# A change to a kernel

A Trainium2 kernel in Tile. Each change is traced through the code before it is run; then its result is given, and at the end why.

## The inputs

From the reference program:

~~~python
D_MODEL = 1024
BATCH = 1
SEQ = 256
DEPTH = 1
MIX_WIDTH = D_MODEL
HGRN_WIDTH = MIX_WIDTH // 2
HGRN_HEADS = 4
HGRN_HEAD_DIM = HGRN_WIDTH // HGRN_HEADS
HGRN_CHUNK = 64
POOL_WIDTH = MIX_WIDTH - HGRN_WIDTH
POOL_WINDOWS = (2, 4, 8, 16)
POOL_GROUP = POOL_WIDTH // len(POOL_WINDOWS)
IN_PROJ_WIDTH = 4 * HGRN_WIDTH + POOL_WIDTH
N_MEM = 256
XATTN_HEADS = 4
XATTN_HEAD_DIM = D_MODEL // XATTN_HEADS
N_EXPERTS = 32
TOP_K = 4
D_EXPERT = D_MODEL
SWIGLU_LIMIT = 7.0
SWIGLU_ALPHA = 1.702
MOE_BLOCK = 256
DEEPNORM_ALPHA = (2.0 * DEPTH) ** 0.25
DEEPNORM_BETA = (8.0 * DEPTH) ** -0.25
LN_EPS = 1e-5
RMS_EPS = 1e-6
kernel_name = "hgrn2_pool_memxattn_moe_deepnorm"
_drawn_inputs = setup_inputs
def setup_inputs(seed: int = 0) -> dict:
    key = jax.random.key(seed)
    ks = jax.random.split(key, 24)
    f32 = jnp.float32
    nrm = lambda k, shape, s: jax.random.normal(k, shape, f32) * s
    L, D, E, F = DEPTH, D_MODEL, N_EXPERTS, D_EXPERT
    return {
        "x": nrm(ks[0], (BATCH, SEQ, D), 1.0),
        "mem": nrm(ks[1], (BATCH, N_MEM, D), 1.0),
        "w_in": nrm(ks[2], (L, D, IN_PROJ_WIDTH), D ** -0.5),
        "lb_logits": nrm(ks[3], (L + 1, HGRN_WIDTH), 1.0),
        "hgrn_norm_w": 1.0 + nrm(ks[4], (L, HGRN_WIDTH), 0.02),
        "w_pool": nrm(ks[5], (L, len(POOL_WINDOWS), POOL_GROUP, POOL_GROUP), POOL_GROUP ** -0.5),
        "pool_scale": 1.0 + nrm(ks[6], (L, POOL_WIDTH), 0.1),
        "w_out": nrm(ks[7], (L, MIX_WIDTH, D), MIX_WIDTH ** -0.5 * DEEPNORM_BETA),
        "ln1_w": 1.0 + nrm(ks[8], (L, D), 0.02),
        "ln1_b": nrm(ks[9], (L, D), 0.02),
        "w_xq": nrm(ks[10], (L, D, D), D ** -0.5),
        "w_xk": nrm(ks[11], (L, D, D), D ** -0.5),
        "w_xv": nrm(ks[12], (L, D, D), D ** -0.5 * DEEPNORM_BETA),
        "w_xo": nrm(ks[13], (L, D, D), D ** -0.5 * DEEPNORM_BETA),
        "ln2_w": 1.0 + nrm(ks[14], (L, D), 0.02),
        "ln2_b": nrm(ks[15], (L, D), 0.02),
        "w_router": nrm(ks[16], (L, D, E), D ** -0.5),
        "b_router": nrm(ks[17], (L, E), 0.01),
        "w1": nrm(ks[18], (L, E, D, 2 * F), D ** -0.5),
        "b1": nrm(ks[19], (L, E, 2 * F), 0.02),
        "w2": nrm(ks[20], (L, E, F, D), F ** -0.5 * DEEPNORM_BETA),
        "b2": nrm(ks[21], (L, E, D), 0.02),
        "ln3_w": 1.0 + nrm(ks[22], (L, D), 0.02),
        "ln3_b": nrm(ks[23], (L, D), 0.02),
    }
def setup_inputs(seed=0):
    import zlib
    import numpy as np
    out = dict(_drawn_inputs(seed))
    spreads = {}
    factors = {'hgrn_norm_w': 3.66,
     'b_router': 3.906,
     'b1': 8.0,
     'b2': 6.47,
     'ln3_w': 2.827,
     'ln3_b': 2.91}
    for name, (base, spread) in spreads.items():
        noise = np.random.default_rng([zlib.crc32(name.encode()), seed]).standard_normal(out[name].shape)
        drawn = base * np.exp(spread * noise) if base else spread * noise
        out[name] = __import__('jax').numpy.asarray(drawn.astype(out[name].dtype))
    for name, factor in factors.items():
        out[name] = (out[name] * factor).astype(out[name].dtype)
    return out
~~~

## The kernel

This version passes the check below. Parts that the changes do not touch are left out, as marked.

~~~python
from contextlib import ExitStack
import concourse.bass as bass
import concourse.tile as tile
from concourse import mybir
from concourse._compat import with_exitstack
F32 = mybir.dt.float32
F32R = mybir.dt.float32r
BF16 = mybir.dt.bfloat16
I32 = mybir.dt.int32
U32 = mybir.dt.uint32
AF = mybir.ActivationFunctionType
ALU = mybir.AluOpType
AX = mybir.AxisListType
T, D, HD = 256, 1024, 128
NE, FE, CAP = 32, 1024, 64
XH = 4
ALPHA = 2.0 ** 0.25
# ... lines 18 to 89 stand in the diff
        return self
    def __call__(self, *args, **kwargs):
        return self
    def __getitem__(self, item):
        return self
    def __enter__(self):
        return self
# ... lines 97 to 107 stand in the diff
         b_router, w1, b1, w2, b2, ln3_w, ln3_b, out):
    nc = tc.nc
    V, S, G, PE = nc.vector, nc.scalar, nc.gpsimd, nc.tensor
    cst = ctx.enter_context(tc.tile_pool(name="cst", bufs=1))
    sm = ctx.enter_context(tc.tile_pool(name="sm", bufs=2))
    pe_pool = ctx.enter_context(tc.tile_pool(name="pick", bufs=1))
    pp = ctx.enter_context(tc.tile_pool(name="psum", bufs=8, space=bass.MemoryType.PSUM))
    count, box = [0], {"last_load": Blank()}
    def bank(shape=(128, 512)):
        count[0] += 1
        full = pp.tile([128, 512], F32, name=f"ps{count[0]}", tag="ps")
        if tuple(shape) == (128, 512):
            return full
        if len(shape) == 3:
            return full.rearrange("p (a b) -> p a b", a=shape[1])
        return full[: shape[0], : shape[1]]
    def dma(src):
        return lambda t: nc.sync.dma_start(out=t, in_=src)
    def wide(w, c0, c1, k0, k1):
        return w[0].rearrange("(k p) n -> p k n", p=128)[:, k0:k1, c0:c1]
    def last_w2(src):
        def go(t):
            box["last_load"] = nc.sync.dma_start(out=t, in_=src)
        return go
    def ln_src(w, b):
        def go(t):
            nc.sync.dma_start(out=t[:, 0, :], in_=w[0:1, :].to_broadcast([128, D]))
            nc.sync.dma_start(out=t[:, 1, :], in_=b[0:1, :].to_broadcast([128, D]))
        return go
    def halves(src):
        def go(t):
            n = t.shape[1] // 2
# ... lines 140 to 156 stand in the diff
            for n in range(4):
                r0 = row + 32 * (n % 2)
                nc.sync.dma_start(out=t[r0:r0 + 32, n // 2, :], in_=b1[0, :, 512 * n:512 * n + 512])
    def last_xv(src):
        def go(t):
            dma(src)(t)
            small_matrices()
        return go
    def last_f(src):
        def go(t):
            halves(src)(t)
            small_vectors()
        return go
    ring.load("x", [128, 2, D], halves(x[0].rearrange("(c p) d -> p c d", p=128)))
    ring.load("mem", [128, 2, D], dma(mem[0].rearrange("(c p) d -> p c d", p=128)))
    blocks = ("q", "f", "i", "g", "p", "xq0", "xq1")
    for b, name in enumerate(blocks[:5]):
        for j in range(2):
            src = wide(w_in, 512 * b, 512 * b + 512, 4 * j, 4 * j + 4)
            ring.load((name, j), [128, 4, 512], (dma if name != "f" else halves if j == 0 else last_f)(src))
    for name, w in (("xk", w_xk), ("xv", w_xv), ("out", w_out), ("xo", w_xo)):
        for j in range(4):
            src = wide(w, 0, D, 2 * j, 2 * j + 2)
            ring.load((name, j), [128, 2, D], last_xv(src) if (name, j) == ("xv", 3) else dma(src))
    for b in range(2):
        for j in range(2):
            ring.load((f"xq{b}", j), [128, 4, 512], dma(wide(w_xq, 512 * b, 512 * b + 512, 4 * j, 4 * j + 4)))
    ring.load("wpl", [128, 4, 128], dma(w_pool[0].rearrange("g c d -> c g d")))
# ... lines 185 to 197 stand in the diff
    xt = ring.take("x")
    ones = cst.tile([128, 128], BF16, name="ones")
    G.memset(ones, 1.0)
    mt_ = ring.get([128, 2048], I32)
    mf_ = mt_.bitcast(F32)
    tiny = mt_[:, 256:512].rearrange("p (l t) -> p l t", t=32)
# ... lines 204 to 206 left out
    G.iota(idx, pattern=[[1, 128]], base=0, channel_multiplier=0)
    pidx = cst.tile([128, 1], I32, name="pidx")
    G.iota(pidx, pattern=[[0, 1]], base=0, channel_multiplier=1)
    full = mf_[:, 1664:1792]
    V.tensor_copy(out=full, in_=idx)
    fidx = cst.tile([128, CAP + 1], F32, name="fidx")
    V.tensor_copy(out=fidx, in_=full[:, :CAP + 1])
    fp = cst.tile([128, 1], F32, name="fp")
    V.tensor_copy(out=fp, in_=pidx)
    ident = cst.tile([128, 128], F32, name="ident")
    V.tensor_scalar(out=ident, in0=full, scalar1=fp, scalar2=None, op0=ALU.is_equal)
    one1 = ident[0:1, 0:1].to_broadcast([1, 128])
    mhalf = cst.tile([128, 4], F32, name="mhalf")
    G.memset(mhalf, -0.5)
    slot1 = fidx[:, 1:CAP + 1]
    upper = cst.tile([128, 128], BF16, name="upper")
    def warm(n):
        ps = bank((128, 128))
        for _ in range(n):
            tc.keep_in_program_order(PE.matmul(ps, ones, ones, start=True, stop=True))
    def pow_half(o, i, n):
        G.tensor_tensor(out=o, in0=i, in1=mhalf[:, :n], op=ALU.pow)
    def level_mask(dst, l, src, cols, n):
        same, half = mt_[:, 768:768 + n], mt_[:, 1024:1024 + n]
        V.tensor_scalar(out=same, in0=src, scalar1=l, scalar2=None, op0=ALU.logical_shift_right)
        V.tensor_scalar(out=same, in0=same, scalar1=1, scalar2=None, op0=ALU.is_equal)
        V.tensor_scalar(out=half, in0=cols, scalar1=l, scalar2=1, op0=ALU.logical_shift_right, op1=ALU.bitwise_and)
        V.tensor_tensor(out=dst, in0=same, in1=half, op=ALU.mult)
# ... lines 235 to 246 left out
    class Operand:
        def __init__(self, parts, tiles=None):
            self.parts, self.tiles = parts, tiles or parts
        def __getitem__(self, item):
            return Operand([p[item] for p in self.parts])
        def put(self):
            ring.put(*self.tiles)
    class Halves:
        def __init__(self, shape):
            self.shape, self.half = shape, [None, None]
        def __getitem__(self, b):
            if self.half[b] is None:
                t = ring.get([128, 2] + self.shape, F32R)
                self.half[b] = Operand([t[:, 0], t[:, 1]], [t])
            return self.half[b]
        def put(self, *which):
            for b in which or (0, 1):
                self.half[b].put()
    class Features(Halves):
        def __init__(self):
            super().__init__([4, T])
        def __getitem__(self, item):
# ... lines 269 to 271 left out
            if isinstance(k, slice):
                b, k = k.start // 4, slice(k.start % 4, k.start % 4 + k.stop - k.start)
# ... lines 274 to 276 left out
    def product(ps, lhs, rhs, start, stop):
        a, b = lhs.parts, rhs.parts
        PE.matmul(ps, a[0], b[0], start=start, stop=False)
        PE.matmul(ps, a[0], b[1], start=False, stop=False)
        PE.matmul(ps, a[1], b[0], start=False, stop=stop)
    def in_order(ins):
        return tc.keep_in_program_order(ins)
    def store(dst, ps, pin=False):
        i = S.copy(out=dst.parts[0], in_=ps)
        if pin:
            in_order(i)
        i = V.tensor_tensor(out=dst.parts[1], in0=ps, in1=dst.parts[0].bitcast(F32), op=ALU.subtract)
        if pin:
            in_order(i)
    ready = {}
    follows = {}
    for seq in (["f", "q"], ["i", "g", "p", "xk", "xv"], ["out", "xq0", "xq1", "xo"]):
        keys = [(name, j) for name in seq for j in range(2 if name in blocks else 4)]
        for a, b in zip(keys, keys[1:]):
            follows[a] = b
    def prepare(key, pin=False):
        if key is None or key in ready:
# ... lines 299 to 305 stand in the diff
            if pin:
# ... lines 307 to 313 stand in the diff
        return ready[key]
    def projection(name, src, groups, consume, feature, phases=1):
        nt = 2 if name in blocks else 4
        kp = 8 // nt
        n = len({g[0] for g in groups})
        for ph in range(phases):
            mine = [g for g in groups if g[0] * phases // n == ph]
            ps = {}
            for j in range(nt):
                w = weight((name, j))
                for b, *_ in mine:
# ... lines 325 to 329 left out
                for i, ((b, first, last, place, cols, toks), q) in enumerate(steps):
                    k = kp * j + q
                    lhs, rhs = (w[:, q, cols], src[:, k, toks]) if feature else (src[:, k, toks], w[:, q, cols])
                    product(place(ps[b]), lhs, rhs, k == 0 and first, k == 7 and last)
                    if i % kp == kp - 1:
                        yield kp * (0.32 if feature else 0.64)
                if ph == phases - 1:
                    ready.pop((name, j)).put()
            for b in sorted(ps):
                consume(b, ps[b])
    def feature_major(name, src, consume):
        nf = 4 if name in blocks else 8
        groups = [(h // 2, h % 2 == 0, h % 2 == 1, (lambda h: lambda ps: ps[:, 256 * (h % 2):256 * (h % 2) + 256])(h),
                   slice(128 * h, 128 * h + 128), slice(0, T)) for h in range(nf)]
        return projection(name, src, groups, consume, True)
    def token_major(name, src, consume, phases=1):
        nn = 1 if name in blocks else 2
        groups = [(nn * c + n, True, True, lambda ps: ps, slice(512 * n, 512 * n + 512), slice(128 * c, 128 * c + 128))
                  for c in range(2) for n in range(nn)]
        return projection(name, src, groups, lambda i, ps: consume(i // nn, i % nn, ps), False, phases)
    def run(gen):
        for _ in gen:
            pass
    side, finished = [], set()
    def fill(us):
        while us > 0 and side:
            try:
                us -= next(side[0][1])
            except StopIteration:
                finished.add(side.pop(0)[0])
    def finish(name):
        while name not in finished:
            fill(0.01)
    def transposed(src, dst, c, pin=False):
        for j in range(2):
            ps = bank((128, 4, 128))
            for k in range(4):
                PE.transpose(ps[:, k, :], src[:, c, 128 * (4 * j + k):128 * (4 * j + k) + 128], ident)
            store(dst[:, 4 * j:4 * j + 4, 128 * c:128 * c + 128], ps, pin)
            yield 0.4
    xT = Features()
    warm(26)
    run(transposed(xt, xT, 0, True))
    rest = transposed(xt, xT, 1, True)
# ... lines 374 to 376 left out
    warm(12)
    prepare(("f", 1), True)
    with tc.issue_after(box["split"].ins):
        constants()
    vecT = cst.tile([128, 32], F32, name="vecT")
    lb = cst.tile([128, 4], F32, name="lb")
# ... lines 383 to 389 stand in the diff
        V.tensor_tensor(out=lmx, in0=vecT[:, 0:4], in1=vecT[:, 4:8], op=ALU.max)
        for r in range(2):
            V.tensor_tensor(out=le[:, r, :], in0=vecT[:, 4 * r:4 * r + 4], in1=lmx, op=ALU.subtract)
        S.activation(out=le, in_=le, func=AF.Exp)
        lsum = sm.tile([128, 4], F32, name="lsum")
        V.tensor_tensor(out=lsum, in0=le[:, 0, :], in1=le[:, 1, :], op=ALU.add)
# ... lines 396 to 398 left out
    kq = ring.get([128, 2, 4, T])
    ks, qp = kq[:, 0], kq[:, 1]
    raw = ring.get([128, 2, 4, T])
# ... lines 402 to 412 left out
    def take_q(a, ps):
        z = ps.rearrange("p (h t) -> p h t", h=2)
        S.copy(out=qr[:, 2 * a:2 * a + 2, :], in_=z)
# ... lines 416 to 418 left out
    sc = ring.get([128, 2, 4, 2, 128])
    scT = sc[:, 0]
    val = sc[:, 1].rearrange("p a b c -> p (a b c)").rearrange("p (c v) -> p c v", c=2)
    fb = ring.get([128, 2, 1024])
    gate = fb[:, 1].rearrange("p (c v) -> p c v", c=2)
    G.memset(scT, 0.0)
    mixT = Features()
    def take_gate(c, n, ps):
        S.activation(out=gate[:, c, :], in_=ps, func=AF.Sigmoid)
        V.tensor_tensor(out=gate[:, c, :], in0=gate[:, c, :], in1=ps, op=ALU.mult)
    def values():
        yield from token_major("i", xT, lambda c, n, ps: S.copy(out=val[:, c, :], in_=ps))
# ... lines 431 to 496 left out
        ps = bank((128, 4, 128))
# ... lines 498 to 506 left out
        ps = bank((128, 4, 128))
# ... lines 508 to 524 left out
        ps = small_scores(a, ks, qr)
# ... lines 526 to 556 left out
    ps = bank((128, 4, 128))
    for h in range(4):
        PE.matmul(ps[:, h, :], ks[:, h, 0:128], qp[:, h, 128:256], start=True, stop=True)
    S.copy(out=sxT, in_=ps)
# ... lines 561 to 565 left out
    for c in range(2):
        ps = bank((128, 4, 128))
# ... lines 568 to 578 left out
        ops.append((ps, rr))
    for c, (ps, rr) in enumerate(ops):
        for h in range(4):
            vv = slice(128 * h, 128 * h + 128)
            V.scalar_tensor_tensor(out=rec[:, c, vv], in0=ps[:, h, :], scalar=rr[:, h:h + 1], in1=gate[:, c, vv],
                                   op0=ALU.mult, op1=ALU.mult)
    fill(9)
    for a in range(2):
        ps = bank((128, 4, 128))
        for h in range(2):
            for c in range(2):
                hh = 2 * a + h
                PE.transpose(ps[:, 2 * h + c, :], rec[:, c, 128 * hh:128 * hh + 128], ident)
        for h in range(2):
            hh = 2 * a + h
            store_scaled(mixT[:, hh, :], ps[:, 2 * h:2 * h + 2, :].rearrange("p a b -> p (a b)"), vecT[:, 8 + hh:9 + hh])
    fill(2)
    finish("xk")
    fill(9)
    ring.put(mt_, kq, sc, fb, sx)
    def add_residual(dst, src, c, n, ps, st):
        nn = slice(512 * n, 512 * n + 512)
# ... lines 601 to 611 left out
        mean, rd = scale
        in_order(V.scalar_tensor_tensor(out=dst, in0=src, scalar=mean, in1=w, op0=ALU.subtract, op1=ALU.mult))
        V.scalar_tensor_tensor(out=dst, in0=dst, scalar=rd, in1=b, op0=ALU.mult, op1=ALU.add)
    def center(r, c, st):
        mean, rd = scale_of(st)
# ... lines 617 to 625 stand in the diff
            else:
                in_order(S.activation(out=dst[:, q, :], in_=ps[:, q, :], func=AF.Identity, scale=w, bias=b))
    def sublayer(name, src, res, norm, flip, early=None, gap=None, first=None):
        st = [sm.tile([128, 2, 6], F32, name="st") for _ in range(2)]
        w = {}
# ... lines 631 to 634 left out
        ps = [[bank(), bank()], [bank(), bank()]]
        for j in range(2):
# ... lines 637 to 640 left out
            ready.pop((name, j)).put()
            if first:
                first(j)
        src.put(0)
# ... lines 645 to 654 left out
        for j in range(2, 4):
            ready.pop((name, j)).put()
# ... lines 657 to 661 left out
        src.put(1)
# ... lines 663 to 689 left out
        S.copy(out=b1s, in_=raw)
# ... lines 691 to 696 left out
        ps = bank((128, 2, 256))
# ... lines 698 to 712 left out
    def attend_out(c, a):
        pt = bank((128, 4, 128))
# ... lines 715 to 719 left out
        ps = bank((128, 2, 256))
# ... lines 721 to 761 left out
        ps = bank((128, NE))
        in_order(PE.matmul(ps, one1, brow, start=True, stop=False))
# ... lines 764 to 768 left out
        in_order(V.max(out=mx, in_=ps))
        mi = sm.tile([128, 8], U32, name="mi")
        in_order(V.max_index(out=mi, in_max=mx, in_values=ps))
        oh = pe_pool.tile([128, 4, NE], F32, name="oh", tag="pT", bufs=2)
        in_order(V.tensor_tensor(out=oh, in0=fidx[:, :NE].unsqueeze(1).to_broadcast([128, 4, NE]),
                                 in1=mi[:, 0:4].unsqueeze(2).to_broadcast([128, 4, NE]), op=ALU.is_equal))
# ... lines 775 to 777 left out
    def rank(c):
        rk = bank((128, NE))
        in_order(PE.matmul(rk, upper, selb[:, c, :], start=True, stop=c == 0))
        if c == 1:
            in_order(PE.matmul(rk, ones, selb[:, 0, :], start=False, stop=True))
        in_order(V.scalar_tensor_tensor(out=rm[:, c, :], in0=rk, scalar=1.0, in1=selb[:, c, :], op0=ALU.add,
                                        op1=ALU.mult))
# ... lines 785 to 795 left out
    def b2_src(t):
        for row, half, src in ((0, 0, b2[0]), (NE, 0, ln2_b), (64, 0, ln2_w), (96, 0, ln3_w), (96, 1, ln3_b)):
            nc.sync.dma_start(out=t[row:row + src.shape[0], half, :], in_=src)
    ring.load("b2", [128, 2, D], b2_src)
    def bias(ps, n, bias_of, start=True):
        in_order(PE.matmul(ps, bias_of(n), b1s[:, n // 2], start=start, stop=False))
    def biased(bias_of):
        ps = [bank() for _ in range(4)]
# ... lines 804 to 806 left out
    def selector(parts):
        sel = pe_pool.tile([128, 2, 2, CAP], F32R, name="sel", tag="sel")
        a, b = [p.unsqueeze(3).to_broadcast([128, 2, 2, CAP]) for p in parts]
        in_order(V.tensor_tensor(out=sel, in0=a, in1=b, op=ALU.add))
        return lambda n: sel[:, n % 2].rearrange("p s m -> p (s m)")
    def static_bias(i):
        rows = ident.rearrange("p (r q e) -> p r q e", r=2, q=2)
        return selector([rows[:, r, :, 2 * i:2 * i + 2] for r in range(2)])
    def flip_z(c):
        if c == 0:
            box["x2T"] = ring.get([128, 8, T])
        x2T = box["x2T"]
# ... lines 819 to 825 stand in the diff
        warm(16)
        lg.append(logits(0))
    sublayer("xo", oT, xt, center, flip_z, early=first_logits, gap=lambda: choose(0, lg[0]),
             first=later_heads)
    z2 = xt
    warm(24)
    def overflow():
        cps = bank((128, NE))
        for c in range(2):
            in_order(PE.matmul(cps, ones, selb[:, c, :], start=c == 0, stop=c == 1))
        cmax = cst.tile([128, 1], F32, name="cmax")
        in_order(V.reduce_max(out=cmax, in_=cps, axis=AX.X))
        in_order(V.tensor_scalar(out=cmax, in0=cmax, scalar1=float(CAP), scalar2=float(NP), op0=ALU.is_gt, op1=ALU.mult))
        trips = cst.tile([128, 1], I32, name="trips")
        in_order(V.tensor_copy(out=trips, in_=cmax))
        return trips
    def add_to_sum(yacc, scratch):
        b2t = box["b2t"] = ring.take("b2")
# ... lines 844 to 847 left out
        ps = bank((NE, 256))
        for c in range(2):
            in_order(PE.transpose(ps[:, 128 * c:128 * c + 128], gsel[:, c, :], ident))
        in_order(S.copy(out=gT[0:NE], in_=ps.rearrange("p (c t) -> p c t", c=2)))
        for n in range(2):
            nn = slice(512 * n, 512 * n + 512)
            wps = bank()
            in_order(PE.matmul(wps, alphas[64:65, :], b2t[64:65, 0, nn], start=True, stop=True))
            for c in range(2):
                ps = bank()
                in_order(PE.matmul(ps, gT[0:NE + 1, c, :], b2t[0:NE + 1, 0, nn], start=True, stop=True))
                in_order(V.tensor_tensor(out=yacc[:, c, nn], in0=yacc[:, c, nn], in1=ps, op=ALU.add))
                in_order(V.tensor_tensor(out=scratch[:, nn], in0=z2[:, c, nn], in1=wps, op=ALU.mult))
                in_order(V.tensor_tensor(out=yacc[:, c, nn], in0=yacc[:, c, nn], in1=scratch[:, nn], op=ALU.add))
    def last_vectors():
        b2t = box["b2t"]
        box["wb3"] = wb3 = ring.get([128, 2, D])
        for j in range(2):
            for n in range(2):
                nn = slice(512 * n, 512 * n + 512)
                ps = bank()
                in_order(PE.matmul(ps, ident[96:97, 96:97].to_broadcast([1, 128]), b2t[96:97, j, nn], start=True, stop=True))
                in_order(S.copy(out=wb3[:, j, nn], in_=ps))
        ring.put(b2t)
    xg = pe_pool.tile([128, 8, 128], F32, name="xg", tag="xg")
    def slots():
        return pe_pool.tile([128, 2, 2, CAP], F32, name="p1", tag="p1")
    def place(p1, c, rcol, base):
        return in_order(V.tensor_tensor(out=p1[:, c], in0=base.unsqueeze(1).to_broadcast([128, 2, CAP]),
                        in1=rcol.unsqueeze(2).to_broadcast([128, 2, CAP]), op=ALU.is_equal))
    def weigh(p1, gcol):
        ps = bank((128, 264))
        for c in range(2):
            in_order(PE.transpose(ps[:, 128 * c:128 * c + 128], p1[:, c].rearrange("p e s -> p (e s)"), ident))
        for c in range(2):
            in_order(PE.matmul(ps[:, 256:258], p1[:, c].rearrange("p e s -> p (e s)"), gcol[:, c, :], start=c == 0, stop=c == 1))
        pT = pe_pool.tile([128, 256], F32R, name="pT", tag="pT", bufs=2)
        gate = pe_pool.tile([128, 1], F32, name="gate", tag="gate", bufs=2)
        in_order(S.copy(out=pT, in_=ps[:, 0:256]))
        for s in range(2):
            in_order(S.copy(out=gate[CAP * s:CAP * s + CAP, :], in_=ps[CAP * s:CAP * s + CAP, 256 + s:257 + s]))
        return pT, gate
    def gather(ps, p1, c, banks=(0, 1)):
# ... lines 891 to 897 stand in the diff
                scaled(xg[:, 4 * j:4 * j + 4, :], ps[j], 4 * j, j == 1)
    def placed(rcol, base):
        p1 = slots()
        for c in range(2):
            place(p1, c, rcol[:, c, :], base)
        return p1
    def gathered(p1):
# ... lines 905 to 913 stand in the diff
                aside()
            for n in range(4):
# ... lines 916 to 922 stand in the diff
        halves = [slice(512 * n, 512 * n + 512) for n in range(2)]
        for n, nn in enumerate(halves):
            in_order(V.tensor_scalar(out=hb[:, 0, nn], in0=ps[n], scalar1=LIMIT, scalar2=None, op0=ALU.min))
            in_order(V.tensor_scalar(out=hb[:, 1, nn], in0=ps[2 + n], scalar1=LIMIT, scalar2=-LIMIT, op0=ALU.min, op1=ALU.max))
        yield
        for nn in halves:
            in_order(V.scalar_tensor_tensor(out=hb[:, 1, nn], in0=hb[:, 1, nn], scalar=1.0, in1=hb[:, 0, nn],
                                   op0=ALU.add, op1=ALU.mult))
# ... lines 931 to 963 stand in the diff
        yacc = box["yacc"]
        ps = bank((128, nn.stop - nn.start))
        for r in range(2):
            in_order(PE.matmul(ps, pT[:, 128 * c:128 * c + 128], yt[:, r, nn], start=r == 0, stop=r == 1))
        if first:
            in_order(V.tensor_copy(out=yacc[:, c, nn], in_=ps))
            return
        in_order(V.tensor_tensor(out=yacc[:, c, nn], in0=yacc[:, c, nn], in1=ps, op=ALU.add))
    def combine_all(pT, first=False):
        for c in range(2):
            for n in range(2):
                combine(pT, c, slice(512 * n, 512 * n + 512), first)
    def static_cols(i):
        return rm[:, :, 2 * i:2 * i + 2]
# ... lines 978 to 988 stand in the diff
    p1 = slots()
    gps = [bank((128, 4, 128)) for _ in range(2)]
    place(p1, 0, static_cols(0)[:, 0, :], slot1)
    choose(1, lg[1])
    gather(gps, p1, 0, (0,))
    rank(1)
    gather(gps, p1, 0, (1,))
    hps = [bank() for _ in range(4)]
    sel = static_bias(0)
    last_place = place(p1, 1, static_cols(0)[:, 1, :], slot1)
    gather(gps, p1, 1)
# ... lines 1000 to 1002 left out
    hb, picked = [None, None], {}
    trips = overflow()
    def first_aside():
        picked[0] = static_weigh(0, p1)
        box["p1"] = placed(static_cols(1), slot1)
# ... lines 1008 to 1021 stand in the diff
        if n == 1:
            flip_activations(hb[0])
        activate = swiglu(hps, hb[n % 2])
# ... lines 1025 to 1035 stand in the diff
            combine_all(picked.pop(n - 1)[0], n == 1)
        if n == 8:
            add_to_sum(yacc, hb[n % 2][:, 1])
        if n == 10:
            last_vectors()
        if n < NP - 1:
            picked[n + 1] = static_weigh(n + 1, p1)
            biased_banks = biased(sel)
        if n == 0:
            run(activate)
    wb3, (pT, gate), hb2 = box["wb3"], picked[NP - 1], hb[(NP - 1) % 2]
    hb = hb[0]
    st = [cst.tile([128, 3, 6], F32, name=f"st{c}") for c in range(2)]
    def settle(col, n):
        for c in range(2):
            combine(pT, c, slice(col, col + n))
            in_order(V.bn_stats(out=st[c][:, {0: 0, 512: 1, 896: 2}[col], :], in_=yacc[:, c, col:col + n]))
    waiting = None
    for col, n, k0, m in LAST:
        if k0 == 0:
# ... lines 1056 to 1063 stand in the diff
            weighted(ps, gate, slice(col, col + n))
            waiting = (col, n)
    settle(*waiting)
    fin = ring.get([128, 2, D])
    def final_norm():
        mv = sm.tile([128, 2, 2], F32, name="mv2")
# ... lines 1070 to 1072 left out
        in_order(V.tensor_scalar(out=rs[:, 0, :], in0=mv[:, :, 1], scalar1=LN_EPS, scalar2=None, op0=ALU.add))
        pow_half(rs[:, 1, :], rs[:, 0, :], 2)
        scale = [(mv[:, c, 0:1], rs[:, 1, c:c + 1]) for c in range(2)]
        for c, n in ((0, 0), (0, 1), (1, 0), (1, 1)):
            nn = slice(512 * n, 512 * n + 512)
# ... lines 1078 to 1080 left out
    with tc.issue_after(box["last_load"].ins):
        n_trips = nc.values_load(trips[0:1, 0:1], min_val=0, max_val=NP)
    cnt_e = cst.tile([128, 2], F32, name="cnt_e")
    V.tensor_copy(out=cnt_e, in_=fidx[:, 0:2])
    with tc.For_i(0, n_trips, 1) as it:
        work = ring.get([128, 2048])
# ... lines 1087 to 1090 left out
        low, tmp, base = work[:, 72:73], work[:, 96:128], work[:, 128:128 + CAP]
# ... lines 1092 to 1097 left out
            for q in range(2):
                for h in range(2):
                    V.tensor_scalar(out=low, in0=cnt_e[:, s:s + 1], scalar1=float(NE * (2 * h + q)), scalar2=None, op0=ALU.add)
                    V.tensor_tensor(out=bsel[:, h, q, s:s + 1], in0=low, in1=fp, op=ALU.is_equal)
        for r in range(1, T // CAP):
            V.tensor_scalar(out=base, in0=slot1, scalar1=float(CAP * r), scalar2=None, op0=ALU.add)
# ... lines 1104 to 1124 stand in the diff
        for c in range(2):
            for j, (lo, hi) in enumerate(((0, 512), (512, 896), (896, D))):
                V.bn_stats(out=st[c][:, j, :], in_=yacc[:, c, lo:hi])
        final_norm()
_INS = ["x", "mem", "w_in", "lb_logits", "hgrn_norm_w", "w_pool", "pool_scale", "w_out", "ln1_w", "ln1_b", "w_xq",
        "w_xk", "w_xv", "w_xo", "ln2_w", "ln2_b", "w_router", "b_router", "w1", "b1", "w2", "b2", "ln3_w", "ln3_b"]
_OUTS = [((1, 256, 1024), "float32")]
def kernel(**inputs):
    import numpy as _np
    import concourse.bacc as _bacc
    import concourse.tile as _tile
# ... lines 1136 to 1138 left out
    arrays, args = {}, []
    for name in _INS:
        a = _np.ascontiguousarray(inputs[name])
        arrays[f"in_{name}_dram"] = a
        args.append(nc.dram_tensor(f"in_{name}_dram", a.shape, _mybir.dt.from_np(a.dtype), kind="ExternalInput").ap())
    for i, (shape, dtype) in enumerate(_OUTS):
        dt = _mybir.dt.from_np(_np.dtype(dtype))
        args.append(nc.dram_tensor(f"out_{i}_dram", shape, dt, kind="ExternalOutput").ap())
    with _tile.TileContext(nc) as tc:
        decoder_layer(tc, *args)
    r = _run(nc, [arrays], core_ids=[0])
    return r.results[0]["out_0_dram"]
~~~

## The check

Each version is built for the chip and then run in the instruction-level simulator with its race detector on. The run must end, and the outputs must be finite and agree with the reference within bounds. A version can fail by a data race, a semaphore race, a deadlock, NaN or inf, wrong values, a read of memory that it has not written, or a refusal by the build. The simulator fills memory that was never written with NaN and refuses most reads of bytes that still belong to an earlier tile. Tile gives a tile its slot at its first write; tiles of one tag take their slots in the order in which the code first writes them, while other ready work may be reordered; a deadlock over slots is found when the kernel is built.

## Change 1, to the kernel above

~~~diff
--- before.py
+++ after.py
@@ -18,72 +18,147 @@
 LN_EPS, RMS_EPS = 1e-5, 1e-6
 LIMIT, SW_ALPHA = 7.0, 1.702
 WINDOWS = (2, 4, 8, 16)
-SLOTS = 24
-W2_ROWS = (2, 4)
+BUFFERS, SINGLES = 11, 2
+HALF = 2048
+Q1, Q2 = 2, 4
 LAST = ((0, 512, 0, 4), (0, 512, 4, 2), (0, 512, 6, 2), (512, 384, 0, 4), (512, 384, 4, 2), (512, 384, 6, 2),
         (896, 128, 0, 4), (896, 128, 4, 4))
+class Slots:
+    def __init__(self):
+        self.free = [f"b{i}" for i in range(BUFFERS)]
+        self.single = [f"s{i}" for i in range(SINGLES)]
+        self.open = {}
+    def copy(self):
+        new = Slots()
+        new.free, new.single = list(self.free), list(self.single)
+        new.open = {k: (kind, list(used)) for k, (kind, used) in self.open.items()}
+        return new
+    def alloc(self, units, kind):
+        if units == 1:
+            for tag, (k, used) in self.open.items():
+                if k == kind and not all(used):
+                    half = used.index(False)
+                    used[half] = True
+                    return tag, half
+            if self.single:
+                return self.single.pop(0), None
+        if not self.free:
+            return None
+        tag = self.free.pop(0)
+        if units == 2:
+            return tag, None
+        self.open[tag] = (kind, [True, False])
+        return tag, 0
+    def release(self, place):
+        tag, half = place
+        if half is None:
+            (self.single if tag[0] == "s" else self.free).append(tag)
+            return
+        used = self.open[tag][1]
+        used[half] = False
+        if not any(used):
+            del self.open[tag]
+            self.free.append(tag)
 class Ring:
-    def __init__(self, make, n, schedule=None):
-        self.make, self.n, self.schedule = make, n, schedule
-        self.free = [f"r{i}" for i in range(n)]
+    def __init__(self, make, schedule=None):
+        self.make, self.schedule = make, schedule
+        self.slots, self.base = Slots(), {}
         self.held, self.queue, self.done = {}, {}, {}
-        self.time, self.made, self.issued = 0, 0, 0
-        self.begin, self.end, self.wanted = {}, {}, []
-    def _tick(self):
-        if self.schedule is not None:
-            while self.issued < len(self.schedule) and self.schedule[self.issued][0] <= self.time:
-                key = self.schedule[self.issued][1]
-                shape, src = self.queue.pop(key)
-                t = self._slot(shape)
-                src(t)
-                self.done[key] = t
-                self.issued += 1
+        self.time, self.issued = 0, 0
+        self.events, self.tiles = [], []
+    def _tick(self, event):
+        if self.schedule is None:
+            self.events.append(event)
+            return
+        while self.issued < len(self.schedule) and self.schedule[self.issued][0] <= self.time:
+            key = self.schedule[self.issued][1]
+            shape, src = self.queue.pop(key)
+            t = self._tile(shape, F32)
+            src(t)
+            self.done[key] = t
+            self.issued += 1
         self.time += 1
-        return self.time - 1
-    def _slot(self, shape, dtype=F32):
-        self.made += 1
-        if self.schedule is None:
-            return self.make(shape, dtype, None, None)
-        tag = self.free.pop(0)
-        t = self.make(shape, dtype, f"ring{self.made}", tag)
-        self.held[id(t)] = (t, tag)
+    @staticmethod
+    def units(shape):
+        n = 1
+        for m in shape[1:]:
+            n *= m
+        return -(-n // HALF)
+    def _tile(self, shape, dtype):
+        place = self.slots.alloc(self.units(shape), dtype == F32R)
+        tag, half = place
+        if half is None or (half == 0 and not self.slots.open[tag][1][1]):
+            n = HALF if tag[0] == "s" else 2 * HALF
+            self.base[tag] = self.make([128, n], F32R if dtype == F32R else F32, tag)
+        n = 1
+        for m in shape[1:]:
+            n *= m
+        t = self.base[tag][:, HALF * (half or 0):HALF * (half or 0) + n]
+        if dtype == I32:
+            t = t.bitcast(I32)
+        if len(shape) > 2:
+            names = "abcd"[:len(shape) - 1]
+            t = t.rearrange(f"p ({' '.join(names)}) -> p {' '.join(names)}", **dict(zip(names[1:], shape[2:])))
+        self.held[id(t)] = (t, place)
+        return t
+    def _note(self, t):
+        self.tiles.append(t)
         return t
     def get(self, shape, dtype=F32, fill=None):
-        now = self._tick()
-        t = self._slot(shape, dtype)
-        if fill and self.schedule is not None:
+        if self.schedule is None:
+            t = self._note(Blank())
+            self._tick(("get", id(t), self.units(shape), dtype == F32R))
+            return t
+        self._tick(None)
+        t = self._note(self._tile(shape, dtype))
+        if fill:
             fill(t)
-        self.begin[id(t)] = (now, t)
         return t
     def put(self, *tiles):
         for t in tiles:
-            self.end[id(t)] = self._tick()
+            self._tick(("put", id(t)))
             if self.schedule is not None:
-                self.free.append(self.held.pop(id(t))[1])
+                self.slots.release(self.held.pop(id(t))[1])
     def load(self, key, shape, src):
         self.queue[key] = (shape, src)
     def take(self, key):
-        now = self._tick()
-        if self.schedule is not None:
-            return self.done.pop(key)
-        self.queue.pop(key)
-        t = self._slot(None)
-        self.wanted.append((now, key, t))
-        return t
+        if self.schedule is None:
+            t = self._note(Blank())
+            self._tick(("take", id(t), self.units(self.queue.pop(key)[0]), key))
+            return t
+        self._tick(None)
+        return self._note(self.done.pop(key))
     def plan(self):
         assert not self.queue, self.queue
-        used = [0] * (self.time + 1)
-        for now, t in list(self.begin.values()) + [(n, t) for n, _, t in self.wanted]:
-            for i in range(now, self.end.get(id(t), self.time) + 1):
-                used[i] += 1
-        assert max(used) <= self.n, max(used)
-        out, last = [], 0
-        for now, key, _ in self.wanted:
-            while now > last and used[now - 1] < self.n:
-                now -= 1
-                used[now] += 1
-            out.append((now, key))
-            last = now
+        events = self.events
+        takes = [(i, e) for i, e in enumerate(events) if e[0] == "take"]
+        def goes(slots, place, i, end):
+            slots, place = slots.copy(), dict(place)
+            for e in events[i:end]:
+                if e[0] == "get":
+                    place[e[1]] = slots.alloc(e[2], e[3])
+                    if place[e[1]] is None:
+                        return False
+                elif e[0] == "put":
+                    slots.release(place.pop(e[1]))
+            return True
+        slots, place, out, n = Slots(), {}, [], 0
+        for i, e in enumerate(events):
+            while n < len(takes) and (i == 0 or events[i - 1][0] == "put" or takes[n][0] == i):
+                end, load = takes[n]
+                trial = slots.copy()
+                at = trial.alloc(load[2], False)
+                if at is None or not goes(trial, {**place, load[1]: at}, i, end):
+                    assert end > i, (load, slots.free, slots.open)
+                    break
+                slots, place[load[1]] = trial, at
+                out.append((i, load[3]))
+                n += 1
+            if e[0] == "get":
+                place[e[1]] = slots.alloc(e[2], e[3])
+                assert place[e[1]], e
+            elif e[0] == "put":
+                slots.release(place.pop(e[1]))
         return out
 class Blank:
     def __getattr__(self, name):
@@ -97,11 +172,14 @@
     def __exit__(self, *exc):
         return False
 def decoder_layer(tc, *args):
-    dry = Ring(lambda *a: Blank(), SLOTS)
+    dry = Ring(None)
     emit(Blank(), dry, *[Blank() for _ in args])
     with tc.tile_pool(name="ring", bufs=1) as rp:
-        ring = Ring(lambda shape, dtype, name, tag: rp.tile(shape, dtype, name=name, tag=tag), SLOTS, dry.plan())
-        emit(tc, ring, *args)
+        count = [0]
+        def make(shape, dtype, tag):
+            count[0] += 1
+            return rp.tile(shape, dtype, name=f"ring{count[0]}", tag=tag)
+        emit(tc, Ring(make, dry.plan()), *args)
 @with_exitstack
 def emit(ctx: ExitStack, tc: tile.TileContext, ring, x, mem, w_in, lb_logits, hgrn_norm_w, w_pool,
          pool_scale, w_out, ln1_w, ln1_b, w_xq, w_xk, w_xv, w_xo, ln2_w, ln2_b, w_router,
@@ -140,17 +218,20 @@
             for j in range(2):
                 nc.sync.dma_start(out=t[:, n * j:n * j + n], in_=src[:, n * j:n * j + n])
         return go
-    vec = pe_pool.tile([32, 128], F32, name="vec", tag="p1")
+    vec = pe_pool.tile([16, 128], F32, name="vec", tag="p1")
+    vec2 = pe_pool.tile([8, 256], F32, name="vec2", tag="sel")
     def small_vectors():
         row = 0
-        for v, n in ((lb_logits, 8), (hgrn_norm_w, 4), (pool_scale, 4), (ln2_w, 8), (ln2_b, 8)):
+        for v, n in ((lb_logits, 8), (hgrn_norm_w, 4), (pool_scale, 4)):
             nc.sync.dma_start(out=vec[row:row + n, :], in_=v.rearrange("r (h p) -> (r h) p", p=128))
             row += n
+        for row, v in ((0, ln2_w), (4, ln2_b)):
+            nc.sync.dma_start(out=vec2[row:row + 4, :], in_=v.rearrange("r (h x) -> (r h) x", x=256))
     wr = pe_pool.tile([128, 8, NE], F32, name="wr", tag="xg")
     brow = cst.tile([1, NE], F32, name="brow")
     b1s = cst.tile([128, 2, 512], F32R, name="b1s")
     def small_matrices():
-        nc.sync.dma_start(out=wr, in_=w_router[0].rearrange("(k p) e -> p k e", p=128))
+        nc.sync.dma_start(out=wr.rearrange("p (k q) e -> p k (q e)", q=Q1), in_=w_router[0].rearrange("(k p q) e -> p k (q e)", p=128, q=Q1))
         nc.sync.dma_start(out=brow, in_=b_router)
     def b1_src(t):
         for row in range(0, 128, 64):
@@ -185,13 +266,25 @@
     ring.load("ln1", [128, 2, D], ln_src(ln1_w, ln1_b))
     ring.load("b1", [128, 2, 512], b1_src)
     NP = NE // 2
+    def w1_src(e, k):
+        return w1[0, e, 256 * k:256 * k + 256, :].rearrange("(p q) n -> p q n", q=Q1)
+    def both(i, k):
+        def go(t):
+            for s in range(2):
+                nc.sync.dma_start(out=t[:, s, :], in_=w1_src(2 * i + s, k // Q1)[:, k % Q1, :])
+        return go
+    def whole(src):
+        return lambda t: nc.sync.dma_start(out=t, in_=src)
+    for k in range(8):
+        ring.load(("w1", 0, k), [128, 2, 2 * FE], both(0, k))
     for e in range(NE):
-        for k in range(8):
-            ring.load(("w1", e // 2, k, e % 2), [128, 2 * FE], dma(w1[0, e, 128 * k:128 * k + 128, :]))
-        down_src = w2[0, e].rearrange("(j p r) n -> p j r n", p=128, r=W2_ROWS[e // 2 == NP - 1])
+        if e > 1:
+            for k in range(8 // Q1):
+                ring.load(("w1", e // 2, k, e % 2), [128, 2 * Q1 * FE], whole(w1_src(e, k).rearrange("p q n -> p (q n)")))
+        down_src = w2[0, e].rearrange("(j p r) n -> p j r n", p=128, r=Q2)
         if e // 2 < NP - 1:
-            for j in range(4):
-                ring.load(("w2", e // 2, j, e % 2), [128, 2, D], dma(down_src[:, j]))
+            for j in range(8 // Q2):
+                ring.load(("w2", e // 2, j, e % 2), [128, Q2 * D], whole(down_src[:, j].rearrange("p r n -> p (r n)")))
         else:
             for c0, n, k, m in LAST:
                 ring.load(("w2l", c0, k, e % 2), [128, m, n], last_w2(down_src[:, k // 4, k % 4:k % 4 + m, c0:c0 + n]))
@@ -299,7 +392,8 @@
             return
         t = ring.take(key)
         shape = [128, 4, 512] if key[0] in blocks else [128, 2, D]
-        hi, lo = ring.get(shape, F32R), ring.get(shape, F32R)
+        parts = ring.get([128, 2] + shape[1:], F32R)
+        hi, lo = parts[:, 0], parts[:, 1]
         for k in range(shape[1]):
             i = S.copy(out=hi[:, k], in_=t[:, k])
             j = V.tensor_tensor(out=lo[:, k], in0=t[:, k], in1=hi[:, k].bitcast(F32), op=ALU.subtract)
@@ -307,7 +401,7 @@
                 in_order(i)
                 box["split"] = in_order(j)
         ring.put(t)
-        ready[key] = Operand([hi, lo])
+        ready[key] = Operand([hi, lo], [parts])
     def weight(key):
         prepare(key)
         prepare(follows.get(key))
@@ -383,7 +477,9 @@
     om = cst.tile([128, 4], F32, name="om")
     def lower_bound():
         vps = bank((128, 32))
-        in_order(PE.transpose(vps, vec, ident[:32, :32]))
+        in_order(PE.transpose(vps[:, 0:16], vec, ident[:16, :16]))
+        for q in range(Q1):
+            in_order(PE.transpose(vps[:, 16 + 8 * q:24 + 8 * q], vec2[:, q::Q1], ident[:8, :8]))
         V.tensor_copy(out=vecT, in_=vps)
         lmx = sm.tile([128, 4], F32, name="lmx")
         le = sm.tile([128, 2, 4], F32, name="le")
@@ -617,9 +713,13 @@
         for n in range(2):
             nn = slice(512 * n, 512 * n + 512)
             V.tensor_scalar(out=r[:, c, nn], in0=r[:, c, nn], scalar1=mean, scalar2=rd, op0=ALU.subtract, op1=ALU.mult)
+    def features(k):
+        first = 128 * Q1 * (k // Q1) + k % Q1
+        return slice(first, first + 127 * Q1 + 1, Q1)
     def scaled(dst, ps, k, vector):
         for q in range(4):
-            w, b = vecT[:, 16 + k + q:17 + k + q], vecT[:, 24 + k + q:25 + k + q]
+            col = 16 + 8 * (q % Q1) + (k + q) // Q1
+            w, b = vecT[:, col:col + 1], vecT[:, col + 4:col + 5]
             if vector:
                 in_order(V.tensor_scalar(out=dst[:, q, :], in0=ps[:, q, :], scalar1=w, scalar2=b, op0=ALU.mult,
                                          op1=ALU.add))
@@ -819,7 +919,7 @@
         for j in range(2):
             ps = bank((128, 4, 128))
             for k in range(4):
-                in_order(PE.transpose(ps[:, k, :], xt[:, c, 128 * (4 * j + k):128 * (4 * j + k) + 128], ident))
+                in_order(PE.transpose(ps[:, k, :], xt[:, c, features(4 * j + k)], ident))
             scaled(x2T[:, 4 * j:4 * j + 4, 128 * c:128 * c + 128], ps, 4 * j, c == 1 and j == 1)
     lg = []
     def first_logits():
@@ -891,7 +991,7 @@
         for j in banks:
             for k in range(4):
                 kk = 4 * j + k
-                in_order(PE.matmul(ps[j][:, k, :], z2[:, c, 128 * kk:128 * kk + 128],
+                in_order(PE.matmul(ps[j][:, k, :], z2[:, c, features(kk)],
                                    p1[:, c].rearrange("p e s -> p (e s)"),
                                    start=c == 0 and k == 0, stop=c == 1 and k == 3))
             if c == 1:
@@ -905,9 +1005,8 @@
         ps = [bank((128, 4, 128)) for _ in range(2)]
         for c in range(2):
             gather(ps, p1, c)
-    def up(ps, w1t, release, late=None, aside=None):
-        for k in range(8):
-            wt = [w1t(k, s) for s in range(2)]
+    def up(ps, w1t, late=None, aside=None):
+        for k, (wt, used) in enumerate(w1t):
             if k == 2 and late:
                 for n in range(4):
                     bias(ps[n], n, late, False)
@@ -916,7 +1015,7 @@
                 for s in range(2):
                     in_order(PE.matmul(ps[n][CAP * s:CAP * s + CAP, :], xg[:, k, CAP * s:CAP * s + CAP],
                               wt[s][:, 512 * n:512 * n + 512], start=k == 0 and late is not None, stop=k == 7))
-            release(wt)
+            ring.put(*used)
     def activations(hb):
         return hb[:, 0].rearrange("p (k s) -> p k s", k=8)
     def swiglu(ps, hb):
@@ -931,33 +1030,31 @@
             in_order(S.activation(out=hb[:, 0, nn], in_=hb[:, 0, nn], func=AF.Sigmoid, scale=SW_ALPHA))
         for nn in halves:
             in_order(V.tensor_tensor(out=hb[:, 1, nn], in0=hb[:, 1, nn], in1=hb[:, 0, nn], op=ALU.mult))
-    def flip_activations(hb, rows=W2_ROWS[0]):
+    def flip_activations(hb):
         aT = activations(hb)
         for j in range(2):
             pt = bank((128, 4, 128))
             for k in range(4):
                 kk = 4 * j + k
-                r0 = 128 * (kk - kk % rows) + kk % rows
-                in_order(PE.transpose(pt[:, k, :], hb[:, 1, r0:r0 + 127 * rows + 1:rows], ident))
+                r0 = 128 * (kk - kk % Q2) + kk % Q2
+                in_order(PE.transpose(pt[:, k, :], hb[:, 1, r0:r0 + 127 * Q2 + 1:Q2], ident))
             in_order(S.copy(out=aT[:, 4 * j:4 * j + 4, :], in_=pt))
-    def down_step(ps, aT, wt, q, k, nn):
+    def down_step(ps, aT, wt, k, nn):
         for s in range(2):
-            in_order(PE.matmul(ps[CAP * s:CAP * s + CAP, :], aT[:, k, CAP * s:CAP * s + CAP], wt[s][:, q, nn],
+            in_order(PE.matmul(ps[CAP * s:CAP * s + CAP, :], aT[:, k, CAP * s:CAP * s + CAP], wt[s][:, nn],
                       start=k == 0, stop=k == 7))
     def weighted(ps, gate, nn):
         n = nn.stop - nn.start
         in_order(S.activation(out=yt[:, 0, nn], in_=ps[:, :n], func=AF.Copy, scale=gate))
         in_order(V.scalar_tensor_tensor(out=yt[:, 1, nn], in0=ps[:, :n], scalar=gate, in1=yt[:, 0, nn].bitcast(F32), op0=ALU.mult,
                                         op1=ALU.subtract))
-    def down(hb, w2t, release, gate):
+    def down(hb, w2t, gate):
         aT = activations(hb)
         ps = [bank() for _ in range(2)]
-        for j in range(4):
-            wt = [w2t(j, s) for s in range(2)]
-            for q in range(2):
-                for n in range(2):
-                    down_step(ps[n], aT, wt, q, 2 * j + q, slice(512 * n, 512 * n + 512))
-            release(wt)
+        for k, (wt, used) in enumerate(w2t):
+            for n in range(2):
+                down_step(ps[n], aT, wt, k, slice(512 * n, 512 * n + 512))
+            ring.put(*used)
         for n in range(2):
             weighted(ps[n], gate, slice(512 * n, 512 * n + 512))
     def combine(pT, c, nn, first=False):
@@ -978,11 +1075,21 @@
     def static_weigh(i, p1):
         return weigh(p1, gsel[:, :, 2 * i:2 * i + 2])
     def take_w1(i):
-        return lambda k, s: ring.take(("w1", i, k, s))
+        for k in range(8):
+            if i == 0:
+                t = ring.take(("w1", 0, k))
+                yield [t[:, s] for s in range(2)], [t]
+                continue
+            if k % Q1 == 0:
+                pair = [ring.take(("w1", i, k // Q1, s)) for s in range(2)]
+            at = 2 * FE * (k % Q1)
+            yield [t[:, at:at + 2 * FE] for t in pair], pair if k % Q1 == Q1 - 1 else []
     def take_w2(i):
-        return lambda j, s: ring.take(("w2", i, j, s))
-    def release(wt):
-        ring.put(*wt)
+        for k in range(8):
+            if k % Q2 == 0:
+                pair = [ring.take(("w2", i, k // Q2, s)) for s in range(2)]
+            at = D * (k % Q2)
+            yield [t[:, at:at + D] for t in pair], pair if k % Q2 == Q2 - 1 else []
     rank(0)
     lg.append(logits(1))
     ring.put(box["x2T"])
@@ -1008,14 +1115,14 @@
         box["sel"] = static_bias(1)
     for n in range(NP):
         if n == 0:
-            up(hps, take_w1(0), release, sel, first_aside)
+            up(hps, take_w1(0), sel, first_aside)
             p1, sel = box["p1"], box["sel"]
             yt = ring.get([128, 2, D], F32R)
         else:
             if n < NP - 1:
                 p1 = placed(static_cols(n + 1), slot1)
                 sel = static_bias(n + 1)
-            up(biased_banks, take_w1(n), release)
+            up(biased_banks, take_w1(n))
             hps = biased_banks
         if n < 2:
             hb[n] = ring.get([128, 2, FE])
@@ -1025,11 +1132,11 @@
         next(activate)
         if n > 0:
             run(activate)
-            down(hb[(n - 1) % 2], take_w2(n - 1), release, picked[n - 1][1])
+            down(hb[(n - 1) % 2], take_w2(n - 1), picked[n - 1][1])
         if n < NP - 1:
             gathered(p1)
         if n > 0:
-            flip_activations(hb[n % 2], W2_ROWS[n == NP - 1])
+            flip_activations(hb[n % 2])
         if n == 1:
             box["yacc"] = yacc = ring.get([128, 2, D])
         if n > 0:
@@ -1056,8 +1163,8 @@
             ps = bank()
         wt = [ring.take(("w2l", col, k0, s)) for s in range(2)]
         for q in range(m):
-            down_step(ps[:, :n], activations(hb2), wt, q, k0 + q, slice(0, n))
-        release(wt)
+            down_step(ps[:, :n], activations(hb2), [t[:, q] for t in wt], k0 + q, slice(0, n))
+        ring.put(*wt)
         if waiting and k0 == 0:
             settle(*waiting)
         if k0 + m == 8:
@@ -1104,21 +1211,31 @@
             p1 = placed(rc, base)
             gathered(p1)
             pT, gate = weigh(p1, gc)
-            def load1(k, s):
-                def fill(t):
-                    src = w1[0].rearrange("(i s) d n -> i s d n", s=2)[bass.ds(it, 1), s, 128 * k:128 * k + 128, :]
-                    nc.sync.dma_start(out=t, in_=src.rearrange("o p n -> p (o n)"))
-                return ring.get([128, 2 * FE], fill=fill)
-            def load2(j, s):
-                def fill(t):
-                    src = w2[0].rearrange("(i s) d n -> i s d n", s=2)[bass.ds(it, 1), s, 256 * j:256 * j + 256, :]
-                    nc.sync.dma_start(out=t, in_=src.rearrange("o (p r) n -> p (o r) n", r=2))
-                return ring.get([128, 2, D], fill=fill)
+            def load1():
+                for k in range(8):
+                    wt = []
+                    for s in range(2):
+                        def fill(t):
+                            src = w1[0].rearrange("(i s) d n -> i s d n", s=2)[bass.ds(it, 1), s]
+                            src = src[:, 256 * (k // Q1):256 * (k // Q1) + 256, :].rearrange("o (p q) n -> p (o q) n", q=Q1)
+                            nc.sync.dma_start(out=t, in_=src[:, k % Q1, :])
+                        wt.append(ring.get([128, 2 * FE], fill=fill))
+                    yield wt, wt
+            def load2():
+                for k in range(8):
+                    wt = []
+                    for s in range(2):
+                        def fill(t):
+                            src = w2[0].rearrange("(i s) d n -> i s d n", s=2)[bass.ds(it, 1), s]
+                            src = src[:, 512 * (k // Q2):512 * (k // Q2) + 512, :].rearrange("o (p r) n -> p (o r) n", r=Q2)
+                            nc.sync.dma_start(out=t, in_=src[:, k % Q2, :])
+                        wt.append(ring.get([128, D], fill=fill))
+                    yield wt, wt
             hps = biased(selector([bsel[:, h] for h in range(2)]))
-            up(hps, load1, release)
+            up(hps, load1())
             run(swiglu(hps, hb))
             flip_activations(hb)
-            down(hb, load2, release, gate)
+            down(hb, load2(), gate)
             combine_all(pT)
         V.tensor_scalar(out=cnt_e, in0=cnt_e, scalar1=2.0, scalar2=None, op0=ALU.add)
         ring.put(work)
~~~

### Trace

1. Hunks in order.
- `Slots`/`Ring`: 24 tags of 8 KiB become `b0..b10` (4096 words) and `s0,s1` (2048 words). Tiles become views of a base tile, and the body of `plan` is new.
- `decoder_layer`: `make` names the base tiles.
- `vec` shrinks to [16,128]; new `vec2` [8,256] in tag `sel`; `wr` rows are permuted.
- `w1`/`w2` loads: 16 KiB per partition, rows interleaved by `Q1=2`, `Q2=4`.
- `prepare`: `hi` and `lo` share one tile `parts`.
- `lower_bound`: three transposes into `vps`.
- `features`, `scaled`: strided features, new `vecT` columns.
- `flip_z`, `gather`: use `features`.
- `up`, `flip_activations`, `down_step`, `down`, `take_w1`, `take_w2`: generators, `Q2` everywhere.
- Main loop and `LAST` loop: new call forms.
- `load1`, `load2` inside `For_i`.

2. Space. The old ring held 24 × 8192 = 196608 bytes per partition. The new one holds 11 × 16384 + 2 × 8192 = 180224 + 16384 = 196608. `vec2` is 256 × 4 = 1024 bytes and `sel` is 2·2·64·4 = 1024, so that tag does not grow. The total is unchanged.

3. Can a new base be made under a live half? `make` runs when `half is None or (half == 0 and not self.slots.open[tag][1][1])`.
- Fresh buffer: `used=[True,False]`, new base.
- Half 1 taken next: same base.
- Half 0 released and retaken while half 1 lives: `used[1]` is True, same base. The rewrite is an ordinary write-after-read on one tile, which Tile tracks.
- Both released: the tag is deleted from `open` and returns to `free`.

A new base therefore follows, in code order, every access to the old base. This also excludes a slot cycle.

4. Views and types. `kind` is `dtype == F32R`, so F32R halves share a base only with F32R halves. All loads use `F32` bases, so no DMA casts.
- `parts` [128,2,4,512] or [128,2,2,1024] is 4096 words, 2 units, a whole `b` buffer.
- `Halves` [128,2,4,256] is 2048 words, 1 unit.
- `sc` [128,2,4,2,128] uses all four names `abcd`.
- The largest `LAST` tile is 4 × 512 = 2048 words.
- `Operand([hi, lo], [parts])` releases `parts`, the object stored in `held`.

Every view stays inside its base.

5. Do plan and real run agree? Each `get`, each `take` and each tile given to `put` makes one tick in both passes. The plan places loads before event `i`, and `_tick` issues loads with time ≤ `i` before that event's own alloc or release. `_note` keeps the objects alive, so no `id` is reused. The allocation sequences are identical.

6. Can a plan assert fire? `goes` replays every `get` up to the load's own `take`, so a prefetch cannot starve a `get` in that span. What remains is fragmentation at a peak.
- Expert phase: `xt`, two `hb`, `yacc`, `yt`, `b2t`, `wb3` are 7 halves, at worst 7 buffers. A weight pair needs 2 of the other 4, so it fits.
- Mixer phase: the capacity is still 24 halves, and a stranded half per kind is possible. The lines that fix the peak are left out.

The printed lines show no overflow.

7. Feature order into the first expert matmul. `features(k)` starts at 256·(k//2) + k%2 with step 2.
- k=0: 0..254.
- k=3: 257..511.
- k=7: 769..1023, stop 1024, 128 elements.

`w1_src(e, k)` puts row 256k + 2p + q at `[p, q]`. `both(0, k)` takes block k//2, q = k%2: for k=3, rows 256 + 2p + 1, equal to `features(3)`. For i>0, `at = 2048·(k%2)` selects q in the flattened `(q n)` row. `load1` slices the same rows. All three match `xg`.

8. Router weights. `"(k p q) e -> p k (q e)"` written into `"p (k q) e"` gives `wr[p, 2k+q]` = row 256k + 2p + q. This is the order `flip_z` now gives `x2T`. The matmuls in `logits` are left out; a pairing by equal k is consistent.

9. Norm vectors. `vec2` row h (0..3) holds `ln2_w[256h + x]` and rows 4..7 hold `ln2_b`. Transposing `vec2[:, q::2]` ([8,128]) gives column 16 + 8q + h, partition p = feature 256h + 2p + q. `scaled` is called with k = 0 or 4, so `q % 2` is the parity of k+q.
- k=4, q=3: col = 16 + 8 + 3 = 27, feature 768 + 2p + 1, bias at 31.
- k=0, q=0: col 16, bias at 20.

Columns 0:16, 16:24 and 24:32 of `vps` are all written before `V.tensor_copy(out=vecT, in_=vps)`. The Trainium skill's page "PSUM — Partial Sum Buffer" states that several transposes packed into one bank are fine because nothing accumulates, and that a clearing write drops bits, not data. The offsets of 64 and 96 bytes are 4-byte aligned. `vec` needs 8+4+4 = 16 rows, all loaded.

10. Who writes `vec2` first? `small_vectors`, called from the load of `("f", 1)`, which is issued no later than `prepare(("f", 1), True)`. That call stands above the definition of `lower_bound`. In tag `sel`, `vec2` is last read by those transposes, long before `static_bias(0)` writes the first `sel`. The slot order has no cycle.

11. Strided operands. The Trainium skill's page "SBUF — State Buffer" says that later dims of an operand are element steps along the partition, with a 16-bit step field. Steps 2 and 4 stay inside their rows: `xt` at most 1023, `vec2` at most 255. For `hb`, kk=7 gives r0 = 512+3 and last element 515 + 508 = 1023. The form `q::Q1` without a stop is new; no printed line rejects it.

12. Down projection. `down_src[:, j]` holds row 512j + 4p + r. `take_w2` at k uses j = k//4 and `at = 1024·(k%4)`. `flip_activations` at kk=5 gives r0 = 512+1, step 4, which are rows 512 + 4p + 1. They match. `load2` uses the same rows, and the loop's `flip_activations(hb)` now uses `Q2`. The `LAST` loop passes `t[:, q]` with `k0 + q`, as before. `start=k == 0` and `stop=k == 7` are kept.

13. Take and put balance.
- Pair 0 loads eight keys `("w1",0,k)`, and `e > 1` skips experts 0 and 1 in the second form.
- Pairs 1..15 load 4 × 2 keys, taken at even k and released at odd k, after both steps' matmuls.
- `w2` pairs 0..14 load 2 × 2 keys, released at k = 3 and 7.

The queue empties, so `assert not self.queue` holds. Each `fill` closure runs inside its own `get`, with the current k and s.

14. Inside `For_i`. A weight tile may land in the free half of a base made before the loop. Its DMA precedes its matmuls in the body, and its neighbour half is a disjoint byte range. Bases made in the body are released in the body by `ring.put(*used)` and `ring.put(work)`. No read precedes a write.

15. Weighing. No certain fault was found: space is equal, and all permutations agree by hand. The possible faults are a plan assert from fragmentation in the unseen mixer peak and a builder refusal of a new slice form; neither follows from the printed lines. The riskiest new access is the reuse of half 0 beside a live half 1, closed by `half == 0 and not self.slots.open[tag][1][1]`. The version is expected to pass.

Verdict before the run: it passes the check (chance of passing: 72 in 100).

### Result

The version passed the check. It also gave the right result on a Trainium2 chip.

## Why change 1 passed

A near version deadlocked:

~~~text
DeadlockException: Deadlock detected!
Tile ring45_1506 (needed by I-1507, InstDMACopy from kernel.py::212) is waiting for a slot of tag 'b7' of pool 'ring' (bufs=1); all of that tag's slots are held by ring10_110.
Tile ring47_1512 (needed by I-1513, InstDMACopy from kernel.py::240) is waiting for a slot of tag 'b1' of pool 'ring' (bufs=1); all of that tag's slots are held by ring17_490.
Tile ring36_1278 (needed by I-1281, InstTensorScalarPtr from kernel.py::551) is waiting for a slot of tag 'b2' of pool 'ring' (bufs=1); all of that tag's slots are held by ring21_592.
[cut]
~~~

From that version to this one:

~~~diff
--- before.py
+++ after.py
@@ -88,5 +88,5 @@
         place = self.slots.alloc(self.units(shape), dtype == F32R)
         tag, half = place
-        if not half:
+        if half is None or (half == 0 and not self.slots.open[tag][1][1]):
             n = HALF if tag[0] == "s" else 2 * HALF
             self.base[tag] = self.make([128, n], F32R if dtype == F32R else F32, tag)
~~~

The most fragile place is `_tile`, where two halves share one base tile of a `b` tag in a pool with `bufs=1`. `release` keeps the tag in `open` while either half is used, and `alloc` hands out `used.index(False)`, so half 0 can be given out again while half 1 is still held.

The line `half is None or (half == 0 and not self.slots.open[tag][1][1])` keeps the old base in that case. `make` runs only for a whole buffer, a single, or a buffer just taken from `free`, so every access to the old base stands earlier in the code than the first write of the new one.

The near version had `if not half:`, true for every half 0. It made a second tile of the tag while the holder of half 1 still needed the first. The new tile's first write waits for the tag's one slot, and the old tile's remaining accesses likely depend on work queued behind that write. The message shows this form: `ring45_1506` waits for tag `b7`, whose slot is held by `ring10_110`. It does not say which wait came first; the waits on `b1` and `b2` may be consequences.

The rule, one live tile per tag at `bufs=1`, comes from the code and the message.

The trace in hindsight. Step 3 decided it: it followed half 0 being retaken beside a live half 1 and closed the case with the line that the near version lacks. Step 6 rested on left-out lines for the mixer peak and on an estimate of the expert peak; step 8 rested on the left-out matmuls of `logits`; step 11 closed `q::Q1` only on the absence of a refusal. Step 10 relied on `lower_bound` being called early, at a place not printed. The result settles these for the tested inputs: no plan assert fired, the slice form built, and the values matched. No run shows that the `For_i` body took a trip, so `load1`, `load2` and step 14 count as not run.

To carry over. When a change lets two views share one pool tile of a `bufs=1` tag, run the allocator by hand through the order take both, release the first, take again. Check that no new tile of that tag is made while the other view is still held.
